# A change to a kernel

A Trainium2 kernel in Tile. Each change is traced through the code before it is run; then its result is given, and at the end why.

## The inputs

From the reference program:

~~~python
D_MODEL = 1024
BATCH = 1
SEQ = 512
DEPTH = 2
DEC_BATCH = 1
DEC_SEQ = 32
PAST_LEN = 128
CHUNK = 64
N_MEM = 256
BRANCH = 2 * D_MODEL
MIX_W = 3 * D_MODEL // 2
MEM_W = D_MODEL // 2
MEM_HEADS = 4
MEM_HD = MEM_W // MEM_HEADS
RW_HD = 64
RW_HEADS = MIX_W // RW_HD
LORA = 64
RW_PROJ = 3 * MIX_W + 2 * LORA
RW_IN = RW_PROJ + MEM_W + BRANCH
DF_HD = 64
DF_HEADS = MIX_W // (2 * DF_HD)
DF_VD = 2 * DF_HD
DF_IN = 3 * MIX_W + MEM_W + BRANCH
Q_BLOCK = 128
N_RWKV = (DEPTH + 1) // 2
N_DIFF = DEPTH // 2
EPS = 1e-6
GN_EPS = 64e-5
NEG_INF = -1e30
kernel_name = 'hybrid_rwkv7_diffattn_stream_step'
~~~

The reference program's inputs, by name, type and shape:

~~~text
x_prompt: float32 [1, 512, 1024]
mem_prompt: float32 [1, 256, 1024]
x_sample: float32 [1, 32, 1024]
state_rwkv: float32 [1, 1, 24, 64, 64]
state_shift: float32 [1, 1, 4736]
cache_k: float32 [1, 1, 128, 12, 128]
cache_v: float32 [1, 1, 128, 12, 128]
cache_mem_k: float32 [2, 1, 256, 4, 128]
cache_mem_v: float32 [2, 1, 256, 4, 128]
norm_w: float32 [2, 1024]
mem_norm_w: float32 [2, 1024]
w_mem_k: float32 [2, 1024, 512]
w_mem_v: float32 [2, 1024, 512]
w_out: float32 [2, 2048, 1024]
final_norm_w: float32 [1024]
rw_in: float32 [1, 1024, 7296]
rw_mu: float32 [1, 4736]
rw_w0: float32 [1, 1536]
rw_w_up: float32 [1, 64, 1536]
rw_a0: float32 [1, 1536]
rw_a_up: float32 [1, 64, 1536]
rw_k_k: float32 [1, 1536]
rw_k_a: float32 [1, 1536]
rw_r_k: float32 [1, 24, 64]
rw_ln_w: float32 [1, 1536]
rw_ln_b: float32 [1, 1536]
df_in: float32 [1, 1024, 7168]
df_lq1: float32 [1, 64]
df_lk1: float32 [1, 64]
df_lq2: float32 [1, 64]
df_lk2: float32 [1, 64]
df_subln: float32 [1, 128]
~~~

## The kernel

This version passes the check below. Parts that the changes do not touch are left out, as marked.

~~~python
import math
from contextlib import ExitStack
from itertools import chain, islice
import concourse.bass as bass
import concourse.tile as tile
from concourse import mybir
from concourse.masks import make_identity
F32 = mybir.dt.float32
F32R = mybir.dt.float32r
BF16 = mybir.dt.bfloat16
I32 = mybir.dt.int32
AF = mybir.ActivationFunctionType
ALU = mybir.AluOpType
AX = mybir.AxisListType
P = 128
D = 1024
KT = D // P
TP = 512
TS = 32
T = TP + TS
TH = T // 2
MIXW = 1536
NPAIR = MIXW // P
NMEM = 256
MH = 4
RW_PROJ = 3 * MIXW + 128
NPROJ = RW_PROJ // P
EPS = 1e-6
GN_EPS = 64e-5
KAPPA = 0.5 * math.exp(-0.5)
# ... lines 31 to 37 stand in the diff
NGATED = 4
MADE = 6
HOP, MAIN = 0.27, 0.126
HOPV = (0.0, 0.57, 0.29)
LATER = 0.75
FULL = ("full", 0, 0, 0)
PLAN = [
    [[("val", 0, 0.95, 0), ("prep", 2, 0.1, 0)], [("prep", 2, 0, 0.42)]],
    [[], [("prep", 2, 0, 1.04)]],
    [[("prep", 1, 0.53, 0)], [("prep", 1, 0, 0), ("prep", 2, 0.56, 1.0)]],
    [[("prep", 2, 0, 0)], [("prep", 2, 0, 1.0)]],
# ... lines 49 to 55 left out
    [[("prep", 2, 0.5, 0.58)], [("at", 1, 0, 0), ("fin", -1, 0, 1.0)]],
# ... lines 57 to 79 left out
OUT_ORDER = [0, 1, 2, 3, 4, 5, 6, 7, 8, 9, 10, 12, 13, 14, 15, 11]
# ... lines 81 to 86 left out
ZW = 9 * P
# ... lines 88 to 93 left out
class Trunk:
    def __init__(self, ctx, tc, a, outs):
        self.ctx, self.tc, self.nc, self.a, self.o = ctx, tc, tc.nc, a, outs
    def pool(self, name, bufs, space=None, ctx=None, side=None):
        kw = {"reuse_waits": "tile", "side": side} if space is None else {"space": space}
# ... lines 99 to 102 left out
    def tie(self, queue, ins):
        if self.ordered:
            if queue.last is not None:
# ... lines 106 to 108 left out
    def rsqrt(self, y, x, pool, tag):
        nc = self.nc
        t = pool.tile(list(y.shape), F32, tag=tag, name=tag)
        f = 0.375 ** 0.2
        self.ve.tensor_scalar(y.bitcast(I32), x.bitcast(I32), -0.5, float(0x5F3759DF), ALU.mult, ALU.add)
        self.ve.scalar_tensor_tensor(t[:], y, -0.5 * f, y, ALU.mult, ALU.mult)
        self.ve.tensor_tensor(t[:], t[:], x, ALU.mult)
        self.ve.scalar_tensor_tensor(y, t[:], 1.5 * f, y, ALU.add, ALU.mult)
        self.ve.tensor_tensor(t[:], y, y, ALU.mult)
        self.ve.tensor_tensor(t[:], t[:], x, ALU.mult)
        self.ve.scalar_tensor_tensor(t[:], t[:], -10.0 / 3.0 * f ** 2, t[:], ALU.add, ALU.mult)
        self.ve.scalar_tensor_tensor(y, t[:], 5.0 * f ** 4, y, ALU.add, ALU.mult)
    def params(self, p, name, rows):
        t = p.tile([P, P], F32, name=name)
        r0 = 0
        for src, n in rows:
# ... lines 125 to 141 stand in the diff
        self.mu = PA[:, 0:37]
        self.kk = PA[:, 61:73]
        self.rk = PA[:, 85:97]
        self.lnw = PA[:, 97:109]
        self.lnb = PA[:, 109:121]
        self.subln = PC[:, 37:38]
        self.first = PC[:, 0:37]
        dv = c.tile([P, 160], F32, name="dv")
        self.omm = dv[:, 0:37]
        self.ve.tensor_scalar(self.omm, self.mu, -1.0, 1.0, ALU.mult, ALU.add)
        self.hw0 = dv[:, 74:86]
        self.ha0 = dv[:, 86:98]
        self.ve.tensor_scalar(dv[:, 74:98], PA[:, 37:61], 0.5, None, ALU.mult)
        self.nkk = dv[:, 98:110]
        self.ve.tensor_scalar(self.nkk, self.kk, -1.0, None, ALU.mult)
        self.ka2 = dv[:, 110:122]
        self.ve.tensor_scalar(self.ka2, PA[:, 73:85], 0.5, None, ALU.mult)
        self.omka = dv[:, 122:134]
        self.ve.tensor_scalar(self.omka, PA[:, 73:85], -0.5, 1.0, ALU.mult, ALU.add)
        self.subs = dv[:, 134:135]
        self.ve.tensor_scalar(self.subs, self.subln, 0.5 * (1.0 - LAM_INIT), None, ALU.mult)
    def consts_rwkv(self, c):
# ... lines 164 to 167 left out
        for par in range(2):
            for half in range(2):
                strict = (half == 1) if par == 0 else (half == 0)
                for rb in (0, 64):
                    v = mk[rb : rb + 64, par, half * 64 : half * 64 + 64]
# ... lines 173 to 201 left out
        for at, w in ((64, 1.0), (96, -2.0), (98, 1.0), (100, 1.0)):
            cl2 = c.tile([NCL * NBLK, 1], F32, name=f"cl{at}")
            self.ve.tensor_scalar(cl2[:], cl[:], float(at), None, ALU.is_ge)
# ... lines 205 to 213 left out
        self.shc = c.tile([P, 2, NPROJ], F32, name="shc")
        for t in self.zr[:2] + [self.bk]:
# ... lines 216 to 225 left out
    def load(self, src, c0):
        h = KT // 2
        raws = []
        for q in range(2):
            raw = self.wp.tile([P, h, P], F32, tag="raw", name="raw", bufs=RAWS)
            self.se.dma_start(raw[:], src[q * h * P : (q + 1) * h * P, c0 : c0 + P].rearrange("(k p) c -> p k c", p=P))
            raws.append(raw)
        return raws
    def weights(self, src, c0):
        if self.made:
            return self.made.pop(0)
        w, todo = self.split(self.early.pop(0) if self.early else self.load(src, c0))
        for fn, _ in todo:
            fn()
        return w
    def used(self):
        if self.early:
            w, todo = self.split(self.early.pop(0))
            for fn, _ in todo:
                fn()
            self.made.append(w)
        if self.ahead:
            self.early.append(self.load(*self.ahead.pop(0)))
    def split(self, raw):
        hi = self.wp.tile([P, KT, P], F32R, tag="whi", name="whi", bufs=2)
        lo = self.wp.tile([P, KT, P], F32R, tag="wlo", name="wlo", bufs=2)
        todo = []
        for q in range(2):
            k = slice(q * KT // 2, (q + 1) * KT // 2)
            todo.append((lambda k=k, q=q: self.ae.copy(hi[:, k], raw[q][:]), 0.0))
            todo.append((lambda k=k, q=q: self.ve.tensor_tensor(lo[:, k], raw[q][:], hi[:, k].bitcast(F32), ALU.subtract),
                         LATER))
        return (hi, lo), todo
    def put_off(self, fn, us=0.0):
        self.later.append((fn, us))
        return fn
    def until(self, fn):
        while any(f is fn for f, _ in self.later):
            self.later.pop(0)[0]()
    def some(self, room):
# ... lines 266 to 268 left out
        if self.later and 0 < self.later[0][1] <= room and self.place_no > self.acted + 1:
            fn, us = self.later.pop(0)
            fn()
        if self.later and self.later[0][1] == 0:
            self.later.pop(0)[0]()
            self.acted = self.place_no
        return us
    def gemm(self, blocks, xs, evac, cols=T, parts=2):
# ... lines 277 to 279 left out
        for s in range(parts):
            ps = self.psg.tile([P, 512], F32, tag="g", name="ps_g")
            out = ps[:, :h]
            v = slice(s * h, s * h + h)
            for b, ((hi, lo), (xh, xl)) in enumerate(zip(blocks, xs)):
                for k in range(KT):
                    self.te.matmul(out, hi[:, k, :], xh[:, k, v], start=(b == 0 and k == 0), stop=False)
                    self.te.matmul(out, hi[:, k, :], xl[:, k, v], start=False, stop=False)
                    self.te.matmul(out, lo[:, k, :], xh[:, k, v], start=False, stop=(b == n - 1 and k == KT - 1))
            evac(out, v)
    def proj(self, src, c0, evac):
        self.gemm([self.weights(src, c0)], [(self.hh, self.hl)], evac)
        self.used()
    def steps(self, w, evac):
        for v in (slice(0, TH), slice(TH, T)):
            if len(self.open) > 1:
                self.until(self.open.pop(0))
            ps = self.psg.tile([P, 512], F32, tag="g", name="ps_g")
            for k in range(KT):
                for t, x in ((0, self.hh), (0, self.hl), (1, self.hh)):
                    self.te.matmul(ps[:, :TH], w[t][:, k, :], x[:, k, v], start=k == 0 and x is self.hh and t == 0,
                                             stop=k == KT - 1 and t == 1)
                    if k == KT - 1 and t == 1:
                        self.open.append(evac(ps[:, :TH], v))
                    yield
    @staticmethod
# ... lines 306 to 387 stand in the diff
        raw = self.raw0[0]
        self.raw0.reverse()
        made = {}
        def evac(ps, v):
            self.ae.copy(raw[:, v.start + 1 : v.stop + 1], ps)
            if w is not None and v.start:
                self.put_off(tail)
                self.put_off(add, LATER)
        def tail():
            self.ae.copy(self.shc[:, :, j : j + 1], raw[:, TP : T + 1 : TS].unsqueeze(2))
            made["out"] = p.tile([P, T], F32, tag=tag, name=tag, bufs=bufs)
            self.ae.activation(made["out"][:], raw[:, 1:], AF.Copy, scale=self.omm[:, j : j + 1])
            self.ae.copy(raw[:, TP : TP + 1], self.first[:, j : j + 1])
        def add():
            out = made["out"]
            self.ve.scalar_tensor_tensor(out[:], raw[:, :T], self.mu[:, j : j + 1], out[:], ALU.mult, ALU.add)
        def get():
# ... lines 405 to 411 stand in the diff
        return get, self.steps(w, evac)
    def shift(self, j, tag, bufs):
        return self.shifted(j, tag, bufs)[0]
    def lora_in(self):
        nc = self.nc
        s = self.shift(36, "tmp", 2)()
        self.ae.activation(s[:64, :], s[:64, :], AF.Tanh)
        self.lora = [self.rp.tile([P, T], F32R, name=f"lora{q}") for q in range(2)]
        for q, t in enumerate(self.lora):
            h, l = slice(64 * q, 64 * q + 64), slice(64 - 64 * q, 128 - 64 * q)
            self.ae.copy(t[h, :], s[h, :])
            self.ve.tensor_tensor(t[l, :], s[h, :], t[h, :].bitcast(F32), ALU.subtract)
    def rw_proj(self, pr):
        return [self.shift(12 * q + pr, "rkv", RKV) for q in range(3)]
    def load_up(self, pr):
        self.up = up = self.rp.tile([P, 2, P], F32, tag="r4", name="up", bufs=1)
        for q, n in enumerate(("rw_w_up", "rw_a_up")):
            for rows in (slice(0, 64), slice(64, P)):
                self.se.dma_start(up[rows, q, :], self.a[n][0, :, pr * P : pr * P + P])
    def rw_prep(self, st, rkv):
# ... lines 432 to 440 left out
        self.ae.activation(sq[:], k[:], AF.Square, scale=col(self.kk))
        yield
        for q in range(2):
            h = slice(64 * q, 64 * q + 64)
            self.ve.tensor_tensor(uz[h, q, :], up[h, q, :], uh[h, q, :].bitcast(F32), ALU.subtract)
# ... lines 446 to 448 left out
        pss = self.psm.tile([P, 512], F32, tag="m", name="ps_ss")
# ... lines 450 to 455 left out
        def turned(q, s, dst, bias):
            h = slice(s * TH, s * TH + TH)
            ps = self.psm.tile([P, 512], F32, tag="m", name="ps_wa")
            self.te.matmul(ps[:, :TH], uh[:, q, :], self.lora[q][:, h], start=True, stop=False)
            self.te.matmul(ps[:, :TH], uz[:, q, :], self.lora[q][:, h], start=False, stop=True)
            self.ae.activation(dst[:, h], ps[:, :TH], AF.Tanh, bias=col(bias), scale=0.5)
        yield
        turned(0, 0, th, self.hw0)
        yield
        turned(0, 1, th, self.hw0)
# ... lines 466 to 469 left out
        self.ae.activation(ch(cum[:])[:, :, 1:], th[:, :TP].rearrange("p (c w) -> p c w", w=64), AF.Copy, bias=1.0)
        self.ae.activation(cum[:, 521:CU], th[:, TP:], AF.Copy, bias=1.0)
        yield
        turned(1, 0, ta, self.ha0)
        yield
        turned(1, 1, ta, self.ha0)
# ... lines 476 to 480 left out
        self.ve.tensor_tensor(rr[:, 10:20], self.r20[:, :10], rr[:, :10].bitcast(F32), ALU.subtract)
# ... lines 482 to 484 left out
        self.ae.activation(de[:, :CU], cum[:, :CU], AF.Exp, scale=-KAPPA)
        self.ae.activation(di[:, :CU], cum[:, :CU], AF.Exp, scale=KAPPA)
        yield
        pst = self.psx.tile([P, 512], F32, tag="x", name="ps_rt")
        self.te.transpose(pst[:, :P], rr[:].bitcast(F32), self.ident[:])
# ... lines 490 to 492 left out
        st["dl"] = dl = self.rb.tile([P, 9], F32, tag="dl", name="dl", bufs=4)
        self.ve.tensor_copy(dl[:, :8], ch(de[:])[:, :, 64])
        self.ve.tensor_copy(dl[:, 8:9], de[:, CU - 1 : CU])
        st["zr"] = zr = self.zr[pr % 3]
        bk = self.bk
        ch4 = lambda t: t[:, : 8 * 65].rearrange("p (i a w) -> p i a w", a=2, w=65)
        tok = lambda t: t[:, :TP].rearrange("p (i a w) -> p i a w", a=2, w=64)
        quad = lambda t: t[:, :1024].rearrange("p (i q w) -> p i q w", q=4, w=64)
        def decayed(dst, z, x, d, o):
# ... lines 502 to 505 left out
            self.ve.tensor_tensor(dst[:, so : so + 32], x[:, TP:], d[:, 520 + o : 552 + o], ALU.mult)
        yield
        r = rkv["r"]()
        decayed(zr, 0, r, de, 1)
        yield
        nk = p.tile([P, T], F32, tag="nk", name="nk", bufs=1)
        for q, c0, n in ((0, 0, TP), (1, TP, TS)):
            psb = (self.psx if q else self.psm).tile([P, 512], F32, tag="x" if q else "m", name="ps_b")
            for i in range(4) if q == 0 else (4,):
                m = P if i < 4 else TS
# ... lines 516 to 520 left out
        self.ae.activation(kf[:], ta[:], AF.Identity, bias=col(self.omka), scale=col(self.ka2))
        yield
        na = p.tile([P, T], F32, tag="tmp", name="na", bufs=2)
        self.ae.activation(na[:], ta[:], AF.Copy, bias=-0.5, scale=-0.5)
        decayed(zr, 1, nk, de, 0)
# ... lines 526 to 536 left out
        st["at"] = at = self.at[pr % 3]
        mk = self.mk[:].rearrange("p a (f c) -> p (a f) c", f=2)
        for q in range(2):
            yield
            ps = [self.psm.tile([P, 4, 2, 64], F32, tag="m", name="ps_at") for _ in range(2)]
            for j in range(4):
                c, i, a = 4 * q + j, j // 2, j % 2
                for h in range(2):
                    hp = slice(64 * h, 64 * h + 64)
# ... lines 546 to 559 left out
        ps = [self.psm.tile([P, 512], F32, tag="m", name="ps_ats") for _ in range(2)]
# ... lines 561 to 585 left out
        ps = self.psm.tile([P, 512], F32, tag="m", name="ps_bts")
# ... lines 587 to 641 left out
    def rw_at(self, st):
        at, ats, sc2 = st["at"], st["ats"], st["sc2"]
# ... lines 644 to 651 left out
    def rw_merge(self, st):
        at, p = st["at"], self.rb2
        ab = [at[:, e, 1 - e].rearrange("p i h t -> p (i h) t") for e in range(2)]
        B = [slice(0, 32), slice(32, 64)]
        rows = [(slice(64, 96), slice(96, 128)), (slice(0, 32), slice(32, 64))]
# ... lines 657 to 661 left out
        ps = self.psx.tile([P, 512], F32, tag="x", name="ps_w1")
# ... lines 663 to 665 left out
        wm = p.tile([P, 8, 32], F32, tag="wm", name="wm", bufs=1)
# ... lines 667 to 669 left out
        ps = self.psx.tile([P, 512], F32, tag="x", name="ps_w2")
# ... lines 671 to 676 left out
    def place(self, st, c):
        at, ats, sv, bt = (st[n] for n in ("at", "ats", "sv", "bt"))
        e = c % 2
        zs, ro = (self.H[1], self.H[0]) if e == 0 else (self.H[0], self.H[1])
        A = [at[:, e, f, c // 2] if c < 8 else ats[:, f] for f in (1 - e, e)]
        return e, zs, ro, A, sv[c // 4][:, c % 4, :], bt[c // 4][:, c % 4, :]
    def rw_values(self, st):
        avz, H = self.avz, self.H
        for sets in (((0, 8),), ((1, 3, 5, 7), (2, 4, 6))):
            yield
            ps = [self.psm.tile([P, 4, P], F32, tag="m", name=f"ps_v{cs[0]}") for cs in sets]
            for j in range(len(sets[0])):
                for h in range(2):
                    for q, cs in zip(ps, sets):
                        if j < len(cs):
                            _, zs, ro, A, cv, _ = self.place(st, cs[j])
# ... lines 693 to 697 left out
    def outputs(self, st, cs, ps, i):
        for h in range(2):
            for c in cs:
                _, _, ro, A, cv, _ = self.place(st, c)
# ... lines 702 to 707 left out
        ps = self.psc.tile([P, 4, P], F32, tag="c", name="ps_c")
# ... lines 709 to 741 left out
    def rw_sample(self, st):
# ... lines 743 to 747 left out
        ps = self.psm.tile([P, 4, P], F32, tag="m", name="ps_si")
        self.te.transpose(ps[:, 0, :], sl[:], self.ident[:])
        S = p.tile([P, P], F32, tag="ssi", name="ssi", bufs=1)
# ... lines 751 to 757 left out
        ps = self.psx.tile([P, 4, P], F32, tag="x", name="ps_yc")
# ... lines 759 to 764 left out
        ps = self.psm.tile([P, 512], F32, tag="m", name="ps_sh")
# ... lines 766 to 772 left out
        ps = self.psm.tile([P, 4, P], F32, tag="m", name="ps_so")
# ... lines 774 to 779 left out
    def gate_evac(self, n):
        nc = self.nc
        sg = self.sg[n % SGB]
        def evac(ps, v):
            self.ae.activation(sg[:, v], ps, AF.Tanh, scale=0.5)
            gated = lambda: self.ve.scalar_tensor_tensor(sg[:, v], sg[:, v], 1.0, ps, ALU.add, ALU.mult)
            if not self.ordered:
                return gated()
            done.append(self.put_off(gated, 0.43))
            return gated
# ... lines 790 to 794 left out
    def gate(self, src, c0):
        self.gates += 1
        sg, _, evac = self.gate_evac(self.gates)
# ... lines 798 to 838 left out
    def mem_tiles(self):
        return [self.mp.tile([P, KT, NMEM], F32R, name=n) for n in ("mmh", "mml")]
    def mem_split(self, i, k, mo, mh, ml):
        for j, t in enumerate(mo, k):
            w = self.mnw[i][:, j : j + 1]
            self.ae.activation(mh[:, j, :], t, AF.Copy, scale=w)
            self.ve.scalar_tensor_tensor(ml[:, j, :], t, w, mh[:, j, :].bitcast(F32), ALU.mult, ALU.subtract)
    def mem_again(self, mh, ml):
        p, w, mo = self.mp, self.mnw[1], [None] * KT
        yield
        for k in range(KT + 2):
            if k < KT:
                mo[k] = p.tile([P, NMEM], F32, tag="memo", name="mo", bufs=2)
# ... lines 852 to 860 left out
    def mem_source(self, i, kind):
        a = self.a
        self.mem[i, kind] = [self.dp.tile([P, NMEM], F32, name=f"mkv{kind}{i}{h}") for h in range(MH)]
        return (a["w_mem_k"][i], self.o[6][i, 0]) if kind == 0 else (a["w_mem_v"][i], self.o[7][i, 0])
    def mem_out(self, i, kind, h, t, out, ps_pool, ps_tag):
        nc, p, scr = self.nc, self.mp, self.mem[i, kind][h]
        if kind == 0:
            self.se.dma_start(scr[:], t[:])
        ps = ps_pool.tile([P, 512], F32, tag=ps_tag, name="ps_mkt")
        for j in range(2):
            self.te.transpose(ps[:, j * P : j * P + P], t[:, j * P : j * P + P], self.ident[:])
        tok = p.tile([P, 2, P], F32, tag="memt", name="memt", bufs=2)
        self.ae.copy(tok[:], ps[:, :256].rearrange("p (j c) -> p j c", j=2))
        self.se.dma_start(out[:, h, :].rearrange("(j p) d -> p j d", p=P), tok[:])
        if kind == 1:
            self.se.dma_start(scr[:].rearrange("p (j c) -> p j c", j=2), tok[:])
    def mem_kv(self, i, mh, ml, kind, ps_pool, ps_tag):
        src, out = self.mem_source(i, kind)
        last = None
        for h in range(MH):
            t = self.mp.tile([P, NMEM], F32, tag="memx", name="memx", bufs=2)
            self.gemm([self.weights(src, h * P)], [(mh, ml)], lambda ps, v: self.ae.copy(t[:], ps), cols=NMEM, parts=1)
            self.used()
            if last is not None:
                self.mem_out(i, kind, h - 1, last, out, ps_pool, ps_tag)
            last = t
            yield
        self.mem_out(i, kind, MH - 1, last, out, ps_pool, ps_tag)
    def mem_block(self, i, kind, h, mh, ml, w, out, ps_pool, ps_tag):
        t = self.mp.tile([P, NMEM], F32, tag="memx", name="memx", bufs=2)
        if len(self.open) > 1:
            self.until(self.open.pop(0))
        ps = self.psg.tile([P, 512], F32, tag="g", name="ps_g")
# ... lines 894 to 903 left out
    def softmax(self, ps, n, p, pt=None):
        nc = self.nc
        maps, rows = len(ps), ps[0].shape[0]
        nm = p.tile([P, 2], F32, tag="snm", name="snm", bufs=3)
        rs = p.tile([P, 2], F32, tag="srs", name="srs", bufs=3)
        if pt is None:
            pt = p.tile([P, maps, 512], F32, tag="pt", name="pt", bufs=2)
        for m in range(maps):
            self.ve.tensor_reduce(nm[:rows, m : m + 1], ps[m], AX.X, ALU.max, negate=True)
            self.ae.activation(pt[:rows, m, :n], ps[m], AF.Exp, bias=nm[:rows, m : m + 1],
                                 accum_out=rs[:rows, m : m + 1])
# ... lines 915 to 919 left out
        for _ in range(3):
# ... lines 921 to 923 left out
        for _ in range(9):
# ... lines 925 to 927 left out
        for _ in it:
            pass
    def query_evac(self, p, bufs=1):
        q = p.tile([P, T], F32, tag="mq", name="mq", bufs=bufs)
        return q, lambda ps, v: self.ae.mul(q[:, v], ps, P ** -0.5)
    def mem_steps(self, st, i, h, p):
# ... lines 934 to 945 left out
        ps = self.psm.tile([P, 512], F32, tag="m", name="ps_ck")
# ... lines 947 to 949 left out
        groups, made = ((0, 1), (2, 3), (4,)), []
        def scores(tiles):
# ... lines 952 to 959 left out
            rs = p.tile([P, 2], F32, tag="mrs", name="mrs", bufs=2)
            pt = p.tile([P, 2, NMEM], F32, tag="mp", name="mp", bufs=2)
# ... lines 962 to 965 left out
        def weighted():
            tiles, pt, rs = made[-1]
# ... lines 968 to 970 left out
        def turned(tiles, pt, _):
            k = len(tiles)
            ps = self.psm.tile([P, 512], F32, tag="m", name="ps_mt2")
            for j in range(2):
                for u in range(k):
                    c = (j * k + u) * P
                    self.te.transpose(ps[:, c : c + P], pt[:, u, j * P : j * P + P], self.ident[:])
            c, d = tiles[0] * P, P - TS if tiles[0] == 4 else 0
            self.ae.copy(pT[:, :, c : c + k * P - d], ps[:, : 2 * k * P].rearrange("p (j c) -> p j c", j=2)[:, :, d:])
# ... lines 980 to 986 left out
        turned(*made[0])
# ... lines 988 to 992 left out
        turned(*made[1])
        yield
        turned(*made[2])
# ... lines 996 to 998 left out
        pool, tag = (self.psm, "m") if self.ordered else (self.psg, "g")
        for c0, n, val in ((0, TP, mv), (TP, TS, cv)):
# ... lines 1001 to 1005 left out
    def fetch(self, p, g):
        hi = p.tile([P, T], F32R, name=f"hi{g}")
        if self.o1:
            op, tag = self.lows.get(g, (p, f"lo{g}"))
            return hi, op.tile([P, T], F32R, tag=tag, name=f"lo{g}"), self.o1[g][:]
        lo = p.tile([P, T], F32R, name=f"lo{g}")
        t = lo[:].bitcast(F32)
        self.se.dma_start(t, self.oscr[g // 8][:, g % 8, :])
        return hi, lo, t
    def gated(self, g, hi, lo, t):
        self.ae.copy(hi[:], t)
        (self.nc.gpsimd if g % 2 and self.o1 else self.ve).tensor_tensor(lo[:], t, hi[:].bitcast(F32), ALU.subtract)
        return hi, lo
    def put_split(self, tiles):
        hi, lo, t = tiles
        self.put_off(lambda: self.ae.copy(hi[:], t))
        self.last_split = self.put_off(lambda: self.ve.tensor_tensor(lo[:], t, hi[:].bitcast(F32), ALU.subtract), LATER)
    def w_out_blocks(self, i):
        w = self.a["w_out"][i]
        todo = [(0, 0), (1, 0), (0, 1), (1, 1)] + [(k, q) for k in range(2, KT) for q in range(2)]
        return [(w[q * D : (q + 1) * D, :], k * P) for k, q in todo]
    def w_out(self, i, p, order, consume, extra=None, o=None):
        came, o = [], o or {}
        left = [g for g in order if g not in o]
        def fetch(n=1):
            while left and len(came) < n and (self.o1 or left[0] in self.out):
                g = left.pop(0)
                came.append((g, self.fetch(p, g)))
        def ahead(n):
            for _ in range(n):
                fetch()
                if came:
                    g, t = came.pop(0)
# ... lines 1039 to 1044 left out
        units += [(k, q, half[q], True) for k in range(2, KT) for q in range(2)]
        ws, ps = {}, {}
        halves = [slice(0, TH), slice(TH, T)]
        def products():
            for k, q, gs, last in units:
                if (k, q) not in ws:
                    ws[k, q] = self.weights(None, 0)
                hi, lo = ws[k, q]
                ahead(len([g for g in gs if g not in o]))
                if q == 0 and k not in ps:
                    pool, tag = (self.psc, "c") if k == 1 else (self.psg, "g")
                    ps[k] = [pool.tile([P, 512], F32, tag=tag, name="ps_g") for _ in range(2)]
                end = q == 1 and last
                for vs in [halves] if k < 2 else [[v] for v in halves]:
                    for j, g in enumerate(gs):
                        if k < 2 and (j + k) % 2 == 0:
                            ahead(1)
                        if end and extra is not None and j == len(gs) // 2:
                            extra(k, vs)
                        for v in vs:
                            out = ps[k][v.start // TH][:, :TH]
                            wh, wl = hi[:, g % 8, :], lo[:, g % 8, :]
                            for x, y in ((wh, o[g][0]), (wh, o[g][1]), (wl, o[g][0])):
                                self.te.matmul(out, x, y[:, v], start=q == 0 and g == half[0][0] and x is wh and y is o[g][0],
                                                 stop=end and g == gs[-1] and x is wl)
# ... lines 1070 to 1072 left out
                    if end:
                        for v in vs:
                            consume(k, ps[k][v.start // TH][:, :TH], v)
        return products(), ahead
    def square_sums(self, x, p, sums):
        nc = self.nc
        k, t, v = x
        if k == 0:
            self.ae.activation(sums[:, v], t, AF.Square)
        else:
            sq = p.tile([P, TH], F32, tag="sqn", name="sqn", bufs=2)
            self.ae.activation(sq[:], t, AF.Square)
            self.ve.tensor_tensor(sums[:, v], sums[:, v], sq[:], ALU.add)
    def token_rms(self, sums, p, tiles=range(5)):
        nc = self.nc
        ps = self.psx.tile([P, 512], F32, tag="x", name="ps_n")
        for i in tiles:
            c = min(i * P, T - P)
            for n, t in enumerate(sums):
                self.te.matmul(ps[:, i : i + 1], t[:, c : c + P], self.ones[:, 0:1], start=n == 0, stop=n == len(sums) - 1)
        v = slice(tiles[0], tiles[-1] + 1)
        m = p.tile([P, 5], F32, name=f"tm_m{tiles[0]}")
        r = p.tile([P, 5], F32, name=f"tm_r{tiles[0]}")
        self.ve.tensor_scalar(m[:, v], ps[:, v], 1.0 / D, EPS, ALU.mult, ALU.add)
        self.rsqrt(r[:, v], m[:, v], p, f"tm_t{tiles[0]}")
        return r
    def layer0(self, mem):
        nc, o = self.nc, self.o
        w = self.a["rw_in"][0]
        tc = self.tc
        self.o1 = None
        self.oscr = [self.dp.tile([P, KT, T], F32, name=f"oscr{q}") for q in range(2)]
        mctx, rctx = ExitStack(), self.rctx
        with ExitStack() as ctx:
            cpool = self.pool("rwc", 1, ctx=mctx, side="right")
            ca, ma = (ctx.enter_context(ExitStack()) for _ in range(2))
            self.rp = self.pool("rwa", 1, ctx=ca, side="right")
            self.bk = self.rp.tile([P, ZW], F32, name="bk")
            self.uz = self.rp.tile([P, 2, P], F32R, name="uz")
            self.rr = self.rp.tile([P, P], F32R, name="rr")
# ... lines 1113 to 1120 stand in the diff
            rkv = [{} for _ in range(NPAIR)]
            for q in (1, 0, 2):
                rkv[0]["rkv"[q]] = self.shift(12 * q, "rkv", RKV)
            sts = [{"pr": pr} for pr in range(NPAIR)]
            run, mit = {}, {}
            make = {"fin": self.rw_finish, "val": self.rw_values, "mrg": self.rw_merge, "smp": self.rw_sample,
                    "out": self.rw_outputs, "chain": self.rw_chain}
            def go(kind, pr):
                if kind == "rsq":
                    self.rsqrt(self.r20[:], self.q20[:], self.rk0, "nt20")
                elif 0 <= pr < NPAIR:
                    if kind in ("inv", "back", "at"):
                        {"inv": self.rw_invert, "back": self.rw_back, "at": self.rw_at}[kind](sts[pr])
# ... lines 1134 to 1139 left out
            def add(pr, src, c0, make):
                blocks.append((src, c0, make))
                if pr is not None:
                    each[pr] += 6 * KT
            def add_gate(pr, st, c0, n):
                def make(wt):
                    sg, st["gate"], evac = self.gate_evac(n)
                    yield from self.steps(wt, evac)
# ... lines 1148 to 1153 left out
            def add_query(pr, h):
                def make(wt):
                    mems[h]["q"], evac = self.query_evac(self.ma if h % 2 else self.rb2)
                    yield from self.steps(wt, evac)
                add(pr, w, RW_PROJ + h * P, make)
            def add_mems(i, kind, hl):
                src, out = self.mem_source(i, kind)
                for h in range(MH):
                    def make(wt, h=h):
                        yield from self.mem_block(i, kind, h, *hl(), wt, out, self.psm, "m")
                    add(None, src, h * P, make)
            mems, came, made = [{} for _ in range(MH)], [], {}
            rw_gate = lambda pr, j: add_gate(pr, sts[j], RW_PROJ + 512 + j * P, j % 2)
            mem_gate = lambda pr, h: add_gate(pr, mems[h], RW_PROJ + 512 + MIXW + h * P, h // 2)
            add_mems(0, 1, lambda: mem)
# ... lines 1169 to 1193 left out
            def stream():
                raws = [self.load(*b[:2]) for b in blocks[:2]]
                wt = self.split(raws.pop(0))
                for _ in wt[1]:
                    self.put_off(*_)
                for i, (_, _, make) in enumerate(blocks):
                    wt, todo = wt
                    self.until(todo[-1][0])
                    if i + 2 < len(blocks):
                        raws.append(self.load(*blocks[i + 2][:2]))
                    nxt = self.split(raws.pop(0)) if raws else None
                    for _ in nxt[1] if nxt else ():
                        self.put_off(*_)
                    if make is None:
                        self.made.append(wt)
# ... lines 1209 to 1212 left out
            def fill(n, each=6):
                while n > 0:
                    for _ in range(min(n, each)):
# ... lines 1216 to 1218 left out
            self.ordered = True
# ... lines 1220 to 1233 left out
            self.zr.append(self.rb2.tile([P, ZW], F32, name="zr2"))
# ... lines 1235 to 1238 left out
            self.pads(self.zr[2])
            self.at.append(self.rb2.tile([P, 2, 2, 4, 2, 64], F32, name="at2"))
            for k, n in enumerate(FILL2):
                go("prep", 2)
                if k == 2:
# ... lines 1244 to 1246 left out
                    go("at", 0)
                fill(n)
            for kind, n in zip(("mrg", "mrg", "val", "mrg"), FILL3):
# ... lines 1250 to 1253 left out
            for pr in range(NPAIR):
# ... lines 1255 to 1257 left out
                load = [HOPV[k % 3] + sum(us for x in y for kind, d, _, us in x if 0 <= pr + d < NPAIR) for k, y in enumerate(PLAN)]
# ... lines 1259 to 1298 left out
                if pr + 3 == NPAIR:
# ... lines 1300 to 1305 left out
                    early = self.pool("wo0e", 1, ctx=mctx, side="right")
# ... lines 1307 to 1314 left out
            mh, ml = self.mem_tiles()
        self.x1 = self.pool("x1", 1).tile([P, KT, T], F32, name="x1")
        with ExitStack() as ctx:
            p = self.pool("wo0", 1, ctx=ctx)
            sums = p.tile([P, T], F32, name="sums")
            xs, again = [], self.mem_again(mh, ml)
            def rows(k):
# ... lines 1322 to 1346 left out
            wout, ahead = self.w_out(0, p, OUT_ORDER, consume, residual, made)
# ... lines 1348 to 1370 left out
            rs = self.token_rms((sums,), p)
# ... lines 1372 to 1374 left out
            for i in range(5):
                n = P if i < 4 else TS
                dg = p.tile([P, P], F32, tag="dg", name="dg", bufs=2)
# ... lines 1378 to 1402 left out
    def layer1(self):
# ... lines 1404 to 1407 left out
        order, made = list(range(8)) + [12, 13, 14, 15, 8, 9, 10, 11], {}
        self.lows = {g: (op, f"og{order[i - 2]}") for i, g in enumerate(order) if i > 1}
        with ExitStack() as ctx:
            with ExitStack() as c2:
                p = self.pool("df", 1, ctx=c2)
                m1 = c2.enter_context(ExitStack())
                mp = self.pool("mem1a", 1, ctx=m1, side="right")
# ... lines 1415 to 1446 left out
            rows = [P] * 4 + [TS]
# ... lines 1448 to 1466 left out
            def finish(tiles):
                rs = self.token_rms((sums, last), p, tiles)
# ... lines 1469 to 1476 left out
    def diff_group(self, hg, w, p, nlam, aside):
# ... lines 1478 to 1486 left out
        ss = p.tile([P, 3, 16], F32, tag="oss", name="oss")
        for j in range(4):
# ... lines 1489 to 1495 left out
            rows = [slice(0, 64), slice(64, P)]
            def q_parts(ps, c):
                for m in range(2):
                    hi = qp[rows[m], m, c]
# ... lines 1500 to 1505 left out
            for m in range(2):
                hi = kh[rows[m], m, :]
# ... lines 1508 to 1534 left out
            if j == 3:
                _, srs = self.softmax([ssb[:, m, :] for m in range(2)], P + TS, p, ssb)
# ... lines 1537 to 1539 left out
            for t in range(4):
                n = (t + 1) * P
                S = []
# ... lines 1543 to 1549 left out
                pt, rs = self.softmax(S, n, p)
# ... lines 1551 to 1565 left out
        ps = self.psm.tile([P, 512], F32, tag="m", name="ps_saT")
# ... lines 1567 to 1609 left out
    def run(self):
        PS = bass.MemoryType.PSUM
        self.dp = self.pool("scr", 1, space=bass.MemoryType.DRAM)
        self.psg = self.pool("psg", 3, space=PS)
        self.psm = self.pool("psm", 2, space=PS)
        self.psx = self.pool("psx", 1, space=PS)
        self.psc = self.pool("psc", 2, space=PS)
        self.mem, self.out = {}, set()
        self.ordered, self.later, self.open = False, [], []
        self.place_no = self.acted = 0
        nc = self.nc
        self.te, self.ve, self.ae, self.se = (Queue(self, e) for e in (nc.tensor, nc.vector, nc.scalar, nc.sync))
# ... lines 1622 to 1624 left out
        self.hh = hp.tile([P, KT, T], F32R, name="hh")
        self.hl = hp.tile([P, KT, T], F32R, name="hl")
        self.wp = self.pool("w", 1)
        gp = self.pool("gate", 1)
        self.sg2, self.gates = gp.tile([P, SGB * T], F32, name="sg2"), 0
        self.sg = [self.sg2[:, i * T : i * T + T] for i in range(SGB)]
        self.rctx = ExitStack()
        self.rb = self.pool("rwb", 1, ctx=self.rctx)
        self.zr = [self.rb.tile([P, ZW], F32, name=f"zr{i}") for i in range(2)]
        self.at = [self.rb.tile([P, 2, 2, 4, 2, 64], F32, name=f"at{i}") for i in range(2)]
# ... lines 1635 to 1641 left out
        self.bv.append(self.rk0.tile([P, T], F32, name="bv3"))
        self.early, self.made, self.ahead = [], [], []
        self.mctx = ExitStack()
        self.mp = self.pool("mem0", 1, ctx=self.mctx)
# ... lines 1646 to 1657 left out
def kernel(**inputs):
# ... lines 1659 to 1663 left out
    for name in _INS:
        v = _np.ascontiguousarray(inputs[name])
        arrays[f"in_{name}_dram"] = v
        args.append(nc.dram_tensor(f"in_{name}_dram", v.shape, mybir.dt.from_np(v.dtype), kind="ExternalInput").ap())
    for i, shape in enumerate(_OUTS):
        args.append(nc.dram_tensor(f"out_{i}_dram", shape, F32, kind="ExternalOutput").ap())
# ... lines 1670 to 1673 left out
~~~

## The check

Each version is built for the chip and then run in the instruction-level simulator with its race detector on. The run must end, and the outputs must be finite and agree with the reference within bounds. A version can fail by a data race, a semaphore race, a deadlock, NaN or inf, wrong values, a read of memory that it has not written, or a refusal by the build. The simulator fills memory that was never written with NaN and refuses most reads of bytes that still belong to an earlier tile. Tile gives a tile its slot at its first write; tiles of one tag take their slots in the order in which the code first writes them, while other ready work may be reordered; a deadlock over slots is found when the kernel is built. The race detector takes semaphore waits and drains, with what follows from them, as order. Queue order serves between TensorE's matmuls and transposes, except in the row-tile case below; on another engine it does not order a compute instruction's write after an earlier compute instruction's read, whatever the distance. It also counts as data races, when nothing orders them, two engines on one PSUM bank and 32-partition quadrant, reads included; two matmuls from different row tiles of one tiling mode into one bank and quadrant; and two Pool instructions in which different Q7 cores both read or both write the same 16 partitions, the cores being counted from each operand's start partition. A wait on an engine's compute instruction covers its earlier compute instructions. Most reads of SBUF or PSUM bytes last written under another tensor's name are refused, padding included.

## Change 1, to the kernel above

~~~diff
--- before.py
+++ after.py
@@ -31,7 +31,6 @@
 QB, KB = 2, 1
 RKV = 4
 RB = 2
-NEARLY = 2
 RAWS = 5
 SGB = 2
 HNB = 3
@@ -125,17 +124,13 @@
             self.se.dma_start(t[r0 : r0 + n, :], src)
             r0 += n
         return t, r0
-    def columns(self, par, name):
+    def columns(self, par, name, pool=None, tag="m"):
         src, n = par
         out = self.c.tile([P, n], F32, name=name)
-        ps = self.psm.tile([P, 512], F32, tag="m", name="ps_par")
+        ps = (pool or self.psm).tile([P, 512], F32, tag=tag, name="ps_par")
         self.te.transpose(ps[:, :n], src[:n, :], self.ident[:n, :n])
         self.ve.tensor_copy(out[:], ps[:, :n])
         return out
-    def consts_norm(self, par):
-        PB = self.columns(par, "PB")
-        self.nw = [PB[:, 0:8], PB[:, 8:16]]
-        self.mnw = [PB[:, 16:24], PB[:, 24:32]]
     def consts(self, parA, parC):
         nc, c = self.nc, self.c
         PA, PC = self.columns(parA, "PA"), self.columns(parC, "PC")
@@ -306,82 +301,199 @@
     def two(ap):
         return ap.rearrange("p (s c) -> p s c", s=2)
     def inputs(self):
-        nc, a = self.nc, self.a
+        a, w36, w12 = self.a, NPROJ - 1, 12
+        w = a["rw_in"][0]
+        self.ordered = True
         with ExitStack() as ctx:
             p = self.pool("inp", 1, ctx=ctx)
             xt = [p.tile([P, D], F32, name=f"xt{i}") for i in range(7)]
-            rows = [P] * 4 + [TS] + [P] * 2
-            for i in range(2):
-                self.se.dma_start(xt[5 + i][:], a["mem_prompt"][0, i * P : i * P + P, :])
+            xm, xs, xp = xt[:2], xt[2], xt[3:]
+            rows = [P] * 2 + [TS] + [P] * 4
+            m = self.at[0][:].rearrange("p a b c d e -> p (a b c d e)").rearrange("p (k m) -> p k m", m=NMEM)
+            wm = [self.at[1][:].rearrange("p a b c d e -> p (a b c d e)")[:, i * 512 : i * 512 + 512] for i in range(4)]
+            wm += [self.zr[i // 2][:, i % 2 * 512 : i % 2 * 512 + 512] for i in range(4)]
+            wm = [t.rearrange("p (k c) -> p k c", k=2) for t in wm]
+            def memory(c):
+                for i in range(2):
+                    f = slice(c * D // 2, c * D // 2 + D // 2)
+                    self.se.dma_start(xm[i][:, f], a["mem_prompt"][0, i * P : i * P + P, f])
+            def keys(g, k):
+                self.se.dma_start(wm[4 * g + k], a["w_mem_k"][0][2 * k * P : 2 * k * P + 2 * P, 2 * g * P : 2 * g * P + 2 * P]
+                                  .rearrange("(k p) c -> p k c", p=P))
+            def prompt(i):
+                self.se.dma_start(xp[i][:], a["x_prompt"][0, i * P : i * P + P, :])
+            memory(0)
             parB = self.params(p, "pB", [(a[n].rearrange("l (j p) -> (l j) p", p=P), 16) for n in ("norm_w", "mem_norm_w")])
-            self.early = [self.load(a["w_mem_k"][0], h * P) for h in range(NEARLY)]
-            for i in range(4):
-                self.se.dma_start(xt[i][:], a["x_prompt"][0, i * P : i * P + P, :])
-            self.se.dma_start(xt[4][:TS, :], a["x_sample"][0])
+            keys(0, 0)
+            keys(0, 1)
+            memory(1)
+            keys(0, 2)
+            keys(0, 3)
+            self.se.dma_start(xs[:TS, :], a["x_sample"][0])
+            prompt(0)
+            prompt(1)
+            keys(1, 0)
+            prompt(2)
+            keys(1, 1)
+            prompt(3)
+            keys(1, 2)
+            keys(1, 3)
+            raw36, raw12 = self.load(w, w36 * P), self.load(w, w12 * P)
             parA = self.params(
-                p, "pA", [(a[n][0].rearrange("(j p) -> j p", p=P), m) for n, m in (
+                p, "pA", [(a[n][0].rearrange("(j p) -> j p", p=P), m_) for n, m_ in (
                     ("rw_mu", NPROJ), ("rw_w0", 12), ("rw_a0", 12), ("rw_k_k", 12), ("rw_k_a", 12))]
                 + [(a["rw_r_k"][0].rearrange("(j u) d -> j (u d)", u=2), 12)]
                 + [(a[n][0].rearrange("(j p) -> j p", p=P), 12) for n in ("rw_ln_w", "rw_ln_b")])
             parC = self.params(p, "pC", [(a["state_shift"][0, 0].rearrange("(j p) -> j p", p=P), NPROJ), (a["df_subln"], 1)])
             self.ident = self.c.tile([P, P], F32, name="ident")
-            make_identity(nc, self.ident[:])
+            make_identity(self.nc, self.ident[:])
             self.ones = self.c.tile([P, P], F32, name="ones")
-            nc.gpsimd.memset(self.ones[:], 1.0)
-            self.consts_norm(parB)
-            ss = p.tile([P, 7], F32, name="ss")
+            self.nc.gpsimd.memset(self.ones[:], 1.0)
+            ss, rs = (p.tile([P, 7], F32, name=n) for n in ("ss", "rs"))
             self.ve.memset(ss[:], 1.0)
-            rs = p.tile([P, 7], F32, name="rs")
             self.ae.activation(rs[:, 0:1], ss[:, 0:1], AF.Square)
-            def stats(tiles):
-                for i in tiles:
-                    n = rows[i]
-                    junk = p.tile([P, D], F32, tag="junk", name="junk", bufs=2)
-                    if i in (1, 3, 6):
-                        self.ve.scalar_tensor_tensor(junk[:n, :], xt[i][:n, :], 1.0, xt[i][:n, :], ALU.mult, ALU.mult,
-                                                       accum_out=ss[:n, i : i + 1])
-                    else:
-                        self.ae.activation(junk[:n, :], xt[i][:n, :], AF.Square, accum_out=ss[:n, i : i + 1])
-                v = slice(tiles[0], tiles[-1] + 1)
-                self.ve.tensor_scalar(ss[:, v], ss[:, v], 1.0 / D, EPS, ALU.mult, ALU.add)
-                self.rsqrt(rs[:, v], ss[:, v], p, f"nt{len(tiles)}")
-                for i in tiles:
-                    n = rows[i]
-                    if i in (1, 3, 6):
-                        self.ae.activation(xt[i][:n, :], xt[i][:n, :], AF.Copy, scale=rs[:n, i : i + 1])
-                    else:
-                        self.ve.tensor_scalar(xt[i][:n, :], xt[i][:n, :], rs[:n, i : i + 1], None, ALU.mult)
-            stats([5, 6])
             self.mscr = self.dp.tile([KT // 2, P, 2, NMEM], F32, name="mscr")
-            mh, ml = self.mem_tiles()
-            for k in range(0, KT, 2):
-                ps = self.psm.tile([P, 512], F32, tag="m", name="ps_mt")
+            mo = [p.tile([P, 2, NMEM], F32, name=f"mo{i}") for i in range(4)]
+            rb = p.tile([P, NMEM], F32, name="rsb")
+            pk = [self.psg.tile([P, 512], F32, tag="g", name="ps_g") for _ in range(3)]
+            pk.append(self.psx.tile([P, 512], F32, tag="x", name="ps_x"))
+            tk = p.tile([P, MH, NMEM], F32, name="memk")
+            tk = [tk[:, h, :] for h in range(MH)]
+            ps_mt, ps_t = {}, {}
+            src, out = self.mem_source(0, 0)
+            def turn(k):
+                ps = ps_mt[k] = self.psm.tile([P, 512], F32, tag="m", name="ps_mt")
                 for j in range(2):
                     for i in range(2):
-                        self.te.transpose(ps[:, j * 256 + i * P : j * 256 + i * P + P],
-                                            xt[5 + i][:, (k + j) * P : (k + j) * P + P], self.ident[:])
-                self.mem_split(0, k, [ps[:, :NMEM], ps[:, NMEM:]], mh, ml)
-                mo = p.tile([P, 2, NMEM], F32, tag="mo", name="mo", bufs=2)
-                self.ae.copy(mo[:], ps[:].rearrange("p (j m) -> p j m", j=2))
-                self.se.dma_start(self.mscr[k // 2], mo[:])
-            stats([0, 1, 2, 3, 4])
-            self.consts(parA, parC)
-            for k in range(KT):
-                f = slice(k * P, k * P + P)
-                ps = self.psc.tile([P, 512], F32, tag="c", name="ps_t")
+                        c = (2 * k + j) * P
+                        self.te.transpose(ps[:, j * 256 + i * P : j * 256 + i * P + P], xm[i][:, c : c + P], self.ident[:])
+            def taken(k):
+                v = ps_mt.pop(k)[:].rearrange("p (j m) -> p j m", j=2)
+                c = self.mnw[0][:, 2 * k : 2 * k + 2]
+                self.ve.tensor_tensor(m[:, 2 * k : 2 * k + 2, :], v, c.unsqueeze(2).to_broadcast([P, 2, NMEM]), ALU.mult)
+                self.ae.copy(mo[k][:], v)
+            def key(g, k):
+                for j in range(2):
+                    for h in range(2):
+                        self.te.matmul(pk[2 * g + h][:, :NMEM], wm[4 * g + k][:, j, h * P : h * P + P], m[:, 2 * k + j, :],
+                                       start=k + j == 0, stop=2 * k + j == KT - 1)
+            def square(i, act):
+                n = rows[i]
+                junk = (p.tile([P, D], F32, tag="junk", name="junk", bufs=1) if act else self.sg2)[:n, :D]
+                if act:
+                    self.ae.activation(junk, xt[i][:n, :], AF.Square, accum_out=ss[:n, i : i + 1])
+                else:
+                    self.ve.scalar_tensor_tensor(junk, xt[i][:n, :], 1.0, xt[i][:n, :], ALU.mult, ALU.mult,
+                                                 accum_out=ss[:n, i : i + 1])
+            def roots(v):
+                self.ve.tensor_scalar(ss[:, v], ss[:, v], 1.0 / D, EPS, ALU.mult, ALU.add)
+                self.rsqrt(rs[:, v], ss[:, v], p, f"nt{v.start}")
+            def scaled(i, act):
+                n = rows[i]
+                if act:
+                    self.ae.activation(xt[i][:n, :], xt[i][:n, :], AF.Copy, scale=rs[:n, i : i + 1])
+                else:
+                    self.ve.tensor_scalar(xt[i][:n, :], xt[i][:n, :], rs[:n, i : i + 1], None, ALU.mult)
+            def key_out(h):
+                self.ve.tensor_tensor(tk[h], pk[h][:, :NMEM], rb[:], ALU.mult)
+            def turned(k):
+                ps = ps_t[k] = self.psc.tile([P, 512], F32, tag="c", name="ps_t")
                 for i in range(4):
-                    self.te.transpose(ps[:, i * P : i * P + P], xt[i][:, f], self.ident[:])
-                hv, w = self.hh[:, k, :TP], self.nw[0][:, k : k + 1]
-                self.ae.activation(hv, ps[:], AF.Copy, scale=w)
-                self.ve.scalar_tensor_tensor(self.hl[:, k, :TP], ps[:], w, hv.bitcast(F32), ALU.mult, ALU.subtract)
+                    self.te.transpose(ps[:, i * P : i * P + P], xp[i][:, k * P : k * P + P], self.ident[:])
+            def normed(k):
+                ps, hv, c = ps_t.pop(k), self.hh[:, k, :TP], self.nw[0][:, k : k + 1]
+                self.ae.activation(hv, ps[:], AF.Copy, scale=c)
+                self.ve.scalar_tensor_tensor(self.hl[:, k, :TP], ps[:], c, hv.bitcast(F32), ALU.mult, ALU.subtract)
+            turn(0)
+            PB = self.columns(parB, "PB", self.psc, "c")
+            self.nw = [PB[:, 0:8], PB[:, 8:16]]
+            self.mnw = [PB[:, 16:24], PB[:, 24:32]]
+            turn(1)
+            taken(0)
+            taken(1)
+            key(0, 0)
+            square(0, True)
+            square(1, False)
+            turn(2)
+            taken(2)
+            key(0, 1)
+            turn(3)
+            taken(3)
+            key(0, 2)
+            key(0, 3)
+            square(2, True)
+            square(3, True)
+            square(4, False)
+            roots(slice(0, 5))
+            square(5, True)
+            dg = [p.tile([P, P], F32, name=f"dg{i}") for i in range(2)]
+            for i in range(2):
+                self.ve.tensor_scalar(dg[i][:], self.ident[:], rs[:, i : i + 1], None, ALU.mult)
+            key(1, 0)
+            ps = self.psm.tile([P, 512], F32, tag="m", name="ps_rb")
+            for i in range(2):
+                self.te.matmul(ps[:, i * P : i * P + P], self.ones[:], dg[i][:], start=True, stop=True)
+            scaled(3, True)
+            self.ae.copy(rb[:], ps[:, :NMEM])
+            scaled(4, True)
+            scaled(2, False)
+            square(6, False)
+            roots(slice(5, 7))
+            (hi, lo), todo = self.split(raw36)
+            todo[0][0]()
+            scaled(6, True)
+            scaled(5, False)
+            todo[1][0]()
+            todo[2][0]()
+            key(1, 1)
             ps = self.psm.tile([P, 512], F32, tag="m", name="ps_ts")
             for k in range(KT):
-                self.te.transpose(ps[:, k * TS : k * TS + TS], xt[4][:TS, k * P : k * P + P], self.ident[:TS, :TS])
+                self.te.transpose(ps[:, k * TS : k * TS + TS], xs[:TS, k * P : k * P + P], self.ident[:TS, :TS])
+            key(1, 2)
+            turned(0)
+            turned(1)
+            key(1, 3)
             hs = p.tile([P, KT, TS], F32, name="hs")
             self.ve.tensor_tensor(hs[:], ps[:, : KT * TS].rearrange("p (k t) -> p k t", k=KT),
-                                    self.nw[0].unsqueeze(2).to_broadcast([P, KT, TS]), ALU.mult)
+                                  self.nw[0].unsqueeze(2).to_broadcast([P, KT, TS]), ALU.mult)
             self.ae.copy(self.hh[:, :, TP:], hs[:])
             self.ve.tensor_tensor(self.hl[:, :, TP:], hs[:], self.hh[:, :, TP:].bitcast(F32), ALU.subtract)
+            key_out(0)
+            key_out(1)
+            normed(0)
+            todo[3][0]()
+            wt12, next12 = self.split(raw12)
+            self.first36 = [self.psg.tile([P, 512], F32, tag="g", name="ps_g") for _ in range(2)]
+            for k in range(KT):
+                if k < KT - 1:
+                    normed(k + 1)
+                for t, x in ((hi, self.hh), (hi, self.hl), (lo, self.hh)):
+                    for ps, v in zip(self.first36, (slice(0, TH), slice(TH, T))):
+                        self.te.matmul(ps[:, :TH], t[:, k, :], x[:, k, v], start=k == 0 and x is self.hh and t is hi,
+                                       stop=k == KT - 1 and t is lo)
+                if k < KT - 2:
+                    turned(k + 2)
+                if k in (1, 2):
+                    key_out(k + 1)
+                if k > 2 and k < 7:
+                    self.mem_out(0, 0, k - 3, tk[k - 3], out, self.psm, "m")
+                if k > 2 and k < 7:
+                    next12[k - 3][0]()
+            self.made.append(wt12)
+            self.consts(parA, parC)
+            self.ordered = False
+            self.early, self.ahead = [self.load(w, 0)], [(w, 24 * P)]
+            mh, ml = self.mem_tiles()
+            r2 = rb[:].unsqueeze(1).to_broadcast([P, 2, NMEM])
+            for k in range(4):
+                f = slice(2 * k, 2 * k + 2)
+                lf = m[:, f, :]
+                self.nc.gpsimd.tensor_tensor(lf, lf, r2, ALU.mult)
+                self.ae.copy(mh[:, f, :], lf)
+                self.nc.gpsimd.tensor_tensor(ml[:, f, :], lf, mh[:, f, :].bitcast(F32), ALU.subtract)
+            for k in range(4):
+                self.nc.gpsimd.tensor_tensor(mo[k][:], mo[k][:], r2, ALU.mult)
+                self.se.dma_start(self.mscr[k], mo[k][:])
         return mh, ml
     def shifted(self, j, tag, bufs, w=None):
         p = self.rp
@@ -405,7 +517,11 @@
             self.until(add)
             return made["out"]
         if w is None:
-            self.proj(self.a["rw_in"][0], j * P, evac)
+            if j == NPROJ - 1:
+                for ps, v in zip(self.first36, (slice(0, TH), slice(TH, T))):
+                    evac(ps[:, :TH], v)
+            else:
+                self.proj(self.a["rw_in"][0], j * P, evac)
             tail()
             add()
             return get, None
@@ -1113,8 +1229,6 @@
             self.raw0 = [self.rp.tile([P, T + 1], F32, name=f"raw0{i}") for i in range(2)]
             for t in self.raw0:
                 nc.gpsimd.memset(t[:, 0:1], 0.0)
-            for _ in self.mem_kv(0, *mem, 0, self.psc, "c"):
-                pass
             self.consts_rwkv(cpool)
             self.load_up(0)
             self.lora_in()
~~~

### Trace

1. Hunks in order.
   - `NEARLY` is deleted.
   - `columns` gains `pool` and `tag`, and `consts_norm` goes.
   - `inputs` is rewritten. It sets `self.ordered = True`, borrows `at[0]`, `at[1]`, `zr[0]`, `zr[1]` and `sg2` as scratch, and computes the layer-0 memory keys in fp32. It uses PSUM tags g (3), m (2), x (1) and c (2), and starts projection 36 in two g slots.
   - `shifted` reads `first36` when j is 36.
   - `layer0` drops the `mem_kv(0, *mem, 0, ...)` loop.

2. Do the scratch views fit? `at` is 2·2·4·2·64 = 2048 fp32. `m` is 8×256 = 2048, and `at[1]` gives four windows of 512. `zr` has ZW = 1152, and two windows end at 1024. `sg2` is 2·544 = 1088, against junk of 1024. Each `wm` window reshapes to [P,2,256], which equals the DMA piece of 256 rows by 256 columns. All are inside their tiles and are written and read under the same tensor's name.

3. Does the scratch destroy something set up earlier? Pads for `zr` are written in `consts_rwkv` by the loop `for t in self.zr[:2] + [self.bk]`, which runs in `layer0`, after `inputs`. The third `at` (`at2`) is appended with no initialisation before `go("prep", 2)`, and `zr2` only gets `self.pads`. So neither buffer depends on earlier contents outside the pads. Lines 1635 to 1641 are left out, but `at2` shows that none is needed.

4. Are the keys the same numbers? `turn(k)` transposes columns (2k+j)·P of `xm`. `taken` multiplies by `mnw[0][:, 2k:2k+2]`, one PSUM and one SBUF operand, which VectorE may take. `key(g,k)`:
   - k=0, j=0 has start, writing `pk[2g]` and `pk[2g+1]`.
   - k=3, j=1 gives 2k+j = 7 and stop.
   - Each `pk` is its own bank, so interleaved groups do not clear each other's written bits.

   The token factor is applied later: `ones.T @ dg[i]` gives rs[token] on every partition, and `key_out` multiplies by `rb`. `dg` reads rs columns 0 and 1 after `roots(slice(0, 5))`, and squares 0 to 4 precede that. Both `xm` tiles stay unscaled, so no factor enters twice.

5. Column and row bookkeeping: `xt` = xm0, xm1, xs, xp0..3, with rows [P,P,TS,P,P,P,P]. `square` is called for 0 to 4 before the first roots and 5, 6 before the second. `ss` is memset to 1.0, so the 96 idle rows of column 2 are finite. `scaled` runs for 2, 3, 4, 5 and 6, each after its root. `turn(0)` and `turn(1)` read columns 0 to 511, written by `memory(0)`; `turn(2)` and `turn(3)` need `memory(1)`. The rows come from whole DMAs, so nothing unwritten is read.

6. Do PSUM slots run into a cycle, now that each queue keeps code order?
   - Tag m: turn 0, turn 1, taken 0, taken 1, turn 2, taken 2, turn 3, taken 3, `ps_rb` (freed by `ae.copy(rb[:], ...)`), `ps_ts` (freed by `hs`), then `ps_mkt` four times, then the PA and PC columns. Never more than two are open.
   - Tag c: PB, t0, t1, then t2 at loop k=0, after `normed(0)` has freed t0. Middle trip k=3: `turned(5)` takes t3's slot and `normed(3)` ran at k=2. Last: `turned(7)` at k=5, `normed(7)` at k=6.
   - Tag g: pk0, pk1, pk2, then two `first36`. pk0 and pk1 are released by `key_out(0)` and `key_out(1)` before the loop. pk2 is released at k=1.
   - Tag x: pk3 until `key_out(3)` at k=2.

   Every release stands earlier in the code than the write that needs it, so code order itself is a valid schedule.

7. Weight tiles: `raw` has 5 slots. raw36 and raw12 take four; `load(w, 0)` takes the fifth and one slot freed by raw36's split. `whi`/`wlo` have 2: 36 and 12. `todo[0..2]` run before the loop and `todo[3]` just before it. `next12[0..3]` run at k=3..6. Thus all of wt12 is written before `self.made.append(wt12)`.

8. Does the queue of weights still match the projections? `lora_in` takes 36 from `first36` and calls neither `weights` nor `used`. `shift(12)` pops wt12; `used` splits load(w,0) into `made` and loads 24·P. `shift(0)` pops that; `used` splits 24. `shift(24)` pops that and leaves all lists empty. The order (1,0,2) gives 12, 0, 24, which matches. Whether the left-out lines of `run` set `ahead` or name `NEARLY` is not visible; nothing printed does.

9. `first36` accumulation: k=0 sets start only for (hi, hh), in each of two banks. `stop` falls at k=7 with lo. The sample columns of hh and hl are written before the loop, and `normed(k+1)` precedes the matmuls of k+1. `evac(ps[:, :TH], v)` copies both halves; the psg pool outlives `inputs`. Nothing printed before `lora_in` needs more than the third g slot.

10. `mem_out(0, 0, h, tk[h], ...)`: `key_out(0..3)` all precede k=3, where the first reader stands. `self.mem[0, 0]` is made by `mem_source` inside `inputs`, after `self.mem` is created in `run`, so removing `mem_kv` leaves no reader without a writer. The old output rows [0,0] are still stored.

11. The Pool tail: `lf` = m·rb in place, after the keys' matmuls read `m`. That write after read crosses engines, and it goes through tracked tiles. Operands are all SBUF, which GpSimd needs, and all start at partition 0, so core k stays on its own 16 partitions. `mh` is a rounded copy and `ml` the remainder. `mo` was copied unscaled and becomes x·rs without the weight, as `mscr` held before.

12. Bank sharing: `taken` has VectorE and ScalarE read one bank, and `normed` likewise. The Trainium skill's PSUM page counts such reads as a collision unless they are ordered; same-bank pairs on two engines within one tile are serialised by the dependency tracker. pk, `first36` and `ps_mkt` sit in different banks.

13. Space in `inp`: mo +4 KiB, junk −4 KiB, memk +4 KiB, rsb and dg +1 KiB each, about +6 KiB. The pool closes before `layer0` opens its right-side pools. The total cannot be formed from the printed lines.

14. Weighing: no fault follows from the printed lines. The riskiest new access is `first36` held in PSUM across the end of `inputs`; it closes with `key_out(0)` and `key_out(1)` before its first write and the `evac` loop in `shifted`. The remaining doubts are the unseen space total and the left-out lines of `run`. The version is expected to pass.

Verdict before the run: it passes the check (chance of passing: 77 in 100).

### Result

The version passed the check.

## Why change 1 passed

A near version was refused by the build:

~~~text
AssertionError: In a pool, same tags must have the same bufs, align_bytes and offset, but bufs 2 != 4 or align_bytes 32 != 32 or offset None != None for memx
  line 1329, in fill: next(main)
  line 1323, in stream: yield from make(wt)
  line 1276, in make: yield from self.mem_block(i, kind, h, *hl(), wt, out, self.psm, "m")
  line 1005, in mem_block: t = self.mp.tile([P, NMEM], F32, tag="memx", name="memx", bufs=2)
~~~

From that version to this one:

~~~diff
--- before.py
+++ after.py
@@ -358,5 +358,6 @@
             pk = [self.psg.tile([P, 512], F32, tag="g", name="ps_g") for _ in range(3)]
             pk.append(self.psx.tile([P, 512], F32, tag="x", name="ps_x"))
-            tk = [self.mp.tile([P, NMEM], F32, tag="memx", name="memx", bufs=MH) for _ in range(MH)]
+            tk = p.tile([P, MH, NMEM], F32, name="memk")
+            tk = [tk[:, h, :] for h in range(MH)]
             ps_mt, ps_t = {}, {}
             src, out = self.mem_source(0, 0)
@@ -379,5 +380,5 @@
             def square(i, act):
                 n = rows[i]
-                junk = self.hl[:, 2 * (i % 4) : 2 * (i % 4) + 2, :].rearrange("p k t -> p (k t)")[:n, :D].bitcast(F32)
+                junk = (p.tile([P, D], F32, tag="junk", name="junk", bufs=1) if act else self.sg2)[:n, :D]
                 if act:
                     self.ae.activation(junk, xt[i][:n, :], AF.Square, accum_out=ss[:n, i : i + 1])
@@ -395,5 +396,5 @@
                     self.ve.tensor_scalar(xt[i][:n, :], xt[i][:n, :], rs[:n, i : i + 1], None, ALU.mult)
             def key_out(h):
-                self.ve.tensor_tensor(tk[h][:], pk[h][:, :NMEM], rb[:], ALU.mult)
+                self.ve.tensor_tensor(tk[h], pk[h][:, :NMEM], rb[:], ALU.mult)
             def turned(k):
                 ps = ps_t[k] = self.psc.tile([P, 512], F32, tag="c", name="ps_t")
@@ -487,6 +488,6 @@
             for k in range(4):
                 f = slice(2 * k, 2 * k + 2)
-                lf = ml[:, f, :].bitcast(F32)
-                self.nc.gpsimd.tensor_tensor(lf, m[:, f, :], r2, ALU.mult)
+                lf = m[:, f, :]
+                self.nc.gpsimd.tensor_tensor(lf, lf, r2, ALU.mult)
                 self.ae.copy(mh[:, f, :], lf)
                 self.nc.gpsimd.tensor_tensor(ml[:, f, :], lf, mh[:, f, :].bitcast(F32), ALU.subtract)
~~~

The place where this could most easily break is where the four key tiles live. `mem_out(0, 0, k - 3, tk[k - 3], out, self.psm, "m")` starts only at k=3, after `key_out(3)` at k=2, so all four are held together. This version allocates them with `tk = p.tile([P, MH, NMEM], F32, name="memk")`, a 4 KiB tile per partition in the temporary pool `inp` under its own name.

The near version took them from `self.mp` as tag `memx` with `bufs=MH`, which is 4. `mem_block`, reached through `add_mems(0, 1, lambda: mem)`, later asks the same pool for `tag="memx", name="memx", bufs=2`. The message names that pair: `bufs 2 != 4 ... for memx`. The rule comes from the message: tiles of one tag in one pool must have the same bufs. It is a builder rule, so that version gave no program.

The other risk is PSUM. In the three g slots, `key_out(0)` and `key_out(1)` read pk0 and pk1 before `self.first36` is first written, and `shifted` evacuates both halves before another g tile is seen. The passing run agrees; nothing was run on a chip.

The trace in hindsight. Steps 4, 6, 8 and 9 decided it: token factor applied once, slot order, weight queue, accumulation flags. Recounted, they hold: 12, 0, 24 for the queue, k=1 and k=2 for `key_out(2)` and `key_out(3)`, and +6 KiB in step 13 (4 − 4 + 4 + 1 + 1). Step 12 is false where it puts pk and `first36` in different banks: pk0 to pk2 fill the three g slots, so `first36` takes the slots that pk0 and pk1 release, as step 6 says; only pk2, pk3 and `ps_mkt` are elsewhere. The order of `key_out(0)` and `key_out(1)` before the first write is what makes it safe. Step 8's "nothing printed does" overlooks `self.early, self.made, self.ahead = [], [], []` in `run`, which is harmless because `inputs` sets `early` and `ahead` afterwards. Steps 10 and 13 do not mention that `tk` stands outside `self.mp` and its tag `memx`, the point the near run exposes. Step 3 rested partly on left-out pad lines, and steps 8 and 13 on left-out lines of `run` and an unformed space total; the pass settles those doubts for the build and the simulator.

To carry over. When a change needs more tiles alive at once than an existing tag provides, look up every other `tile()` call with that tag in the same pool and compare its `bufs`, including calls in later phases.
